# A change to a kernel

A Trainium2 kernel in raw Bass. Each change is traced through the code before it is run; then its result is given, and at the end why.

## The inputs

From the reference program:

~~~python
D_MODEL = 1024
BATCH = 1
SEQ = 256
DEPTH = 1
CHUNK = 64
Q_BLOCK = 128
ATT_HEADS = 8
ATT_HEAD_DIM = 64
ATT_WIDTH = ATT_HEADS * ATT_HEAD_DIM
IDX_HEADS = 8
IDX_DIM = 64
TOPK_MAX = 256
REL_BUCKETS = 32
REL_MAX_DIST = 1024
CONV_CH = 512
CONV_WIDTH = 31
N_BRANCH = 2
PEER_HEADS = 8
N_KEYS = 128
N_EXPERTS = N_KEYS * N_KEYS
PEER_QDIM = 256
PEER_HALF = PEER_QDIM // 2
PEER_TOPK = 16
PEER_TOKEN_BLOCK = 128
PLE_DIM = 256
EPS = 1e-6
IN_WIDTHS = (ATT_WIDTH, ATT_WIDTH, ATT_WIDTH, IDX_HEADS * IDX_DIM, IDX_DIM, IDX_HEADS, 2 * CONV_CH, N_BRANCH * D_MODEL)
IN_TOTAL = 3 * ATT_WIDTH + IDX_HEADS * IDX_DIM + IDX_DIM + IDX_HEADS + 2 * CONV_CH + N_BRANCH * D_MODEL
CTX_LEN = 256
GRID_W = 64
D_MIX = D_MODEL
D_CONV = D_MIX // 2
D_RWKV = D_MIX - D_CONV
RWKV_HEAD = 64
RWKV_HEADS = D_RWKV // RWKV_HEAD
W_LORA = 64
A_LORA = 64
G_LORA = 128
N_DIR = 2
D_FF = ((8 * D_MODEL // 3 + 127) // 128) * 128
PROJ = 3 * D_CONV + 3 * D_RWKV + W_LORA + A_LORA + G_LORA
def setup_inputs(seed=0):
    out = dict(first_inputs(seed))
    for name, value in second_inputs(seed + 1).items():
        if name != "x":
            out[name + "_2"] = value
    return out
def setup_inputs(seed=0):
    import zlib
    import numpy as np
    out = dict(_drawn_inputs(seed))
    spreads = {}
    factors = {'rel_bias': 3.026,
     'b_gate': 5.868,
     'q_norm_g': 3.935,
     'k_norm_g': 4.287,
     'conv_ln_b': 3.869,
     'ple_norm_g': 6.212,
     'ctx_2': 8.0,
     'c_ctx_2': 8.0,
     'ada_b_2': 4.541,
     'rw_w0_2': 3.631,
     'rw_w_up_2': 8.0,
     'rw_a0_2': 2.868,
     'rw_k_k_2': 24.172,
     'rw_k_a_2': 8.0,
     'rw_ln_g_2': 5.931,
     'rw_ln_b_2': 64.0,
     'ffn_conv_b_2': 40.77,
     'norm2_g_2': 3.113}
    for name, (base, spread) in spreads.items():
        noise = np.random.default_rng([zlib.crc32(name.encode()), seed]).standard_normal(out[name].shape)
        drawn = base * np.exp(spread * noise) if base else spread * noise
        out[name] = __import__('jax').numpy.asarray(drawn.astype(out[name].dtype))
    for name, factor in factors.items():
        out[name] = (out[name] * factor).astype(out[name].dtype)
    return out
~~~

## The kernel

This version passes the check below. Parts that the changes do not touch are left out, as marked.

~~~python
from contextlib import ExitStack
import math
import numpy as np
import concourse.bass as bass
from concourse import mybir
F32 = mybir.dt.float32
U32 = mybir.dt.uint32
ALU = mybir.AluOpType
ACT = mybir.ActivationFunctionType
AX_X = mybir.AxisListType.X
P = 128
T = 256
TB = T // P
D = 1024
DC = D // P
# ... lines 16 to 19 left out
CC = CONV_CH // P
# ... lines 21 to 23 left out
PH, NK, PK = 8, 128, 16
NSEL = PH * PK
QUARTERS = 4
# ... lines 27 to 43 left out
QUADS, QP = 4, 32
ADA_SLOTS = 4
WSLOTS = 2
ARENA = 35488
# ... lines 48 to 108 left out
def weight_tiles(dram):
# ... lines 110 to 112 left out
    def part(w, k0, kc, c0, n, at=0):
# ... lines 114 to 150 left out
def build(nc, dram, out_dram):
# ... lines 152 to 154 left out
    tile_at = {name: i for i, (name, _, _) in enumerate(tiles)}
    with ExitStack() as ctx:
        sems = {}
        def S(name):
            if name not in sems:
                sems[name] = ctx.enter_context(nc.semaphore(name))
            return sems[name]
# ... lines 162 to 165 left out
        class Steps:
            def __init__(self, eng, name):
                self.eng, self.sem, self.n = eng, S(name), 0
            def run(self, ins):
                ins.then_inc(self.sem, 1)
                self.n += 1
            def settle(self, behind=0):
                if self.n > behind:
                    self.eng.wait_ge(self.sem, self.n - behind)
            def link(self, ins):
                self.run(ins)
                self.settle()
# ... lines 178 to 185 left out
        modT = sb("mod", [P, 6 * DC, 2])
        scaleT = sb("mod_scale", [P, 3, DC])
        onemka = sb("onemka", [P, RC])
        arena = sb("arena", [P, ARENA])
        def K(name, p=P):
            at, n = KC[name]
            return const[0:p, at:at + n]
        def C(name, i=0, n=1):
            at = SC[name][0] + i
            return small[:, at:at + n]
        PS = whole(ctx.enter_context(nc.psum_tensor("psum", [P, 8, 512], F32)), [P, 8, 512])
        G = [PS[:, 2 * i:2 * i + 2, :].rearrange("p i n -> p (i n)") for i in range(2)]
        AUX = PS[:, 4:8, :]
        class Region:
            def __init__(self, at=0):
                self.at = at
            def take(self, n, dt=F32):
                a = arena[:, self.at:self.at + n]
                self.at += n
                assert self.at <= ARENA, self.at
                return a if dt == F32 else a.bitcast(dt)
# ... lines 207 to 209 left out
        sg = chunks(CC)
# ... lines 211 to 238 left out
        onehot = biasm[0:REL_BUCKETS, 3 * P:6 * P]
        relb = biasm[0:REL_BUCKETS, 6 * P:6 * P + AH]
# ... lines 241 to 247 stand in the diff
        dots, gelu, acts = [r.take(RING).rearrange("p (g n) -> p g n", n=GROUP) for _ in range(3)]
        diag = r.take(RING * QP).rearrange("p (g n) -> p g n", g=RING)
        rows = r.take(RING * 2 * D).rearrange("p (g n) -> p g n", g=RING)
        high = r.take(2 * D).rearrange("p (g n) -> p g n", g=2)
        quad_ring = ring[:, tile_at["ple_proj0"] % WSLOTS, 1024:4096].rearrange("p (g n) -> p g n", g=QUADS - 1)
# ... lines 253 to 256 left out
        gatebc = Region(after_mod).take(2 * D).rearrange("p (g n) -> p g n", g=2)
# ... lines 258 to 286 left out
        def scan_memory(full, r, free, beside=None):
# ... lines 288 to 322 left out
        class Split(Region):
            def take(self, n, dt=F32):
                if self.at < after_rows < self.at + n:
                    self.at = hold
                return Region.take(self, n, dt)
        r = Split(0)
        gup = r.take(512)
        x_m = scan_memory(True, r, [r.take(1024), r.take(1024)])
        cb = r.take(1024).rearrange("p (c t) -> p c t", c=RC)
# ... lines 332 to 337 stand in the diff
        facc = r.take(4 * T).rearrange("p (i t) -> p i t", i=4)
        fsil = r.take(4 * T).rearrange("p (i t) -> p i t", i=4)
        fgbc = r.take(D)
        assert r.at <= after_rows
        quad_last = Region(ctx_end).take(D)
# ... lines 343 to 346 left out
        x_m.tiles = ("x_k", "x_lora", "x_v")
        x_m.wide = [AUX[:, 2 * i:2 * i + 2, :].rearrange("p i n -> p (i n)") for i in range(2)]
        x_m.roots = x_m.wide[0]
        x_back = Scan()
        x_back.full, x_back.tiles, x_back.wide = x_m.full, x_m.tiles, x_m.wide
# ... lines 352 to 356 left out
        slot = [ring[:, tile_at[name] % WSLOTS, :].rearrange("p (i n) -> p i n", i=4) for name in ("x_cx", "x_cb")]
# ... lines 358 to 364 left out
        x_m.apart, ctx_m.apart, x_back.apart = False, False, True
# ... lines 366 to 368 left out
        def bc(ap, *shape):
            while len(ap.shape) < len(shape):
                ap = ap.unsqueeze(len(ap.shape))
            return ap.to_broadcast(list(shape))
        n_parts = [0, 0]
        landed_at = []
        for i, (_, _, parts) in enumerate(tiles):
# ... lines 376 to 397 left out
        def pe_tile(pe, name, buffer=True):
            i = tile_at[name]
            _, width, parts = tiles[i]
# ... lines 401 to 449 left out
        def act_norm(act, tag, src, dst, col, ready=(), gain=False):
# ... lines 451 to 456 left out
            nc.scalar.activation(stat[:, col + 2:col + 4], stat[:, col:col + 2], ACT.Sqrt, scale=1.0 / D,
                                 bias=K("eps")).then_inc(S("norm_root"), 1)
# ... lines 459 to 462 left out
        def dve_norm(dve, steps, tag, src, dst, col, gain=None, ready=()):
# ... lines 464 to 470 left out
            for b in range(TB) if gain is not None else (1,):
# ... lines 472 to 474 left out
                else:
                    ins = nc.vector.scalar_tensor_tensor(dst[:, b, :], src[:, b, :], r_, gain, ALU.mult, ALU.mult)
# ... lines 477 to 493 left out
        def copy_turned(eng, tag, banks, gain, shift, dst, odd, which=None):
# ... lines 495 to 512 left out
        ROOT_COLS = dict(n1=0, n2=8, n3=16, n4=32, n5=40, n6=48)
# ... lines 514 to 538 left out
        def act_squares(act, tag, b, i=None, junk=None):
            src = halves_of(xres, b, i)
            at = 1024 if b else 512
            junk = normed_flat[:, at:at + src.shape[-1]] if junk is None else junk
            nc.scalar.activation(junk, src, ACT.Square, accum_out=square_sum(tag, b, i or 0)).then_inc(S("norm_act"), 1)
# ... lines 544 to 548 left out
        def act_root(act, tag, b, whole_sum=False):
# ... lines 550 to 562 left out
            nc.scalar.activation(root_of(tag, b), square_sum(tag, b, 0 if whole_sum else 1), ACT.Sqrt, scale=1.0 / D,
                                 bias=bias).then_inc(S("norm_act"), 1)
# ... lines 565 to 568 left out
        def dve_squares(dve, tag, junk, i=1):
# ... lines 570 to 579 left out
                nc.vector.tensor_scalar(norm_diag[:, b, :], K("ident"), root_of(tag, b), None, ALU.mult).then_inc(
                    S("norm_dve"), 1)
# ... lines 582 to 615 left out
        def copy_chunks(eng, tag, gain, shift, odd):
            for c in range(odd, DC, 2):
# ... lines 618 to 624 left out
                else:
                    ins = nc.scalar.activation(actT[:, c, :], ps, ACT.Identity, scale=gain(c),
                                               bias=shift(c) if shift else 0.0)
# ... lines 628 to 636 left out
            pe_norm_tile(pe, "n1", "glu_g")
# ... lines 638 to 723 left out
                pe_tokens(pe, f"mix_out{i}", mixT)
        def act_first(act):
# ... lines 726 to 732 stand in the diff
            act_root(act, "n1", 1, whole_sum=True)
            act.wait_ge(S("small_in"), 16)
            copy_chunks(act, "n1", lambda c: C("attn_g", c), None, 0)
            act.wait_ge(S("c_in"), 16)
            nc.scalar.activation(silu_c, silu_c, ACT.Silu).then_inc(S("silu_c"), 1)
            act.wait_ge(S("const_rest"), 16)
            nc.scalar.activation(sg, feat(product(act, "glu_g")), ACT.Sigmoid).then_inc(freed("glu_g"), 1)
            for g, name in enumerate(("q", "k")):
                nc.scalar.copy(qk[:, 2 * g:2 * g + 2, :], toks(product(act, name))).then_inc(freed(name), 1)
            act.wait_ge(freed("k"), tile_at["k"] // 2 + 1)
            act.wait_ge(freed("q"), tile_at["q"] // 2 + 1)
            nc.scalar.activation(qksq, qk, ACT.Square).then_inc(S("qk_sq"), 1)
            nc.scalar.copy(vtok, toks(product(act, "v"))).then_inc(freed("v"), 1)
            act.wait_ge(S("toep_pe"), 1)
            nc.scalar.copy(toep, AUX[:, :, :].rearrange("p i (h t) -> p (i h) t", h=2)).then_inc(S("toep_cp"), 1)
            act.wait_ge(S("qk_ss"), 1)
            nc.scalar.activation(qks, qks, ACT.Sqrt, scale=1.0 / HD, bias=K("eps")).then_inc(S("qk_rt"), 1)
            nc.scalar.copy(qiT, feat(product(act, "qi"))).then_inc(freed("qi"), 1)
            out = product(act, "kiwi")
            nc.scalar.copy(kiT, out[:, 0:T])
            nc.scalar.copy(wi, out[:, 512:512 + TB * AH].rearrange("p (b n) -> p b n", b=TB)).then_inc(freed("kiwi"), 1)
            act.wait_ge(freed("kiwi"), tile_at["kiwi"] // 2 + 1)
            act.wait_ge(freed("qi"), tile_at["qi"] // 2 + 1)
            act.sem_inc(S("qi_cp"), 2)
            act.wait_ge(S("qk_t"), 1)
            nc.scalar.activation(qT, AUX[:, 0:2, :].rearrange("p i (c t) -> p (i c) t", t=T), ACT.Copy,
                                 scale=C("q_g")).then_inc(S("qT_cp"), 1)
# ... lines 760 to 765 left out
            def gates_of(i):
                ps = feat(product(act, f"gate{i}"))
                for c in range(4):
                    ins = nc.scalar.activation(gates[:, 4 * i + c, :], ps[:, c, :], ACT.Sigmoid,
                                               bias=C("b_gate", 4 * i + c))
                ins.then_inc(freed(f"gate{i}"), 1)
            gates_of(0)
# ... lines 773 to 779 stand in the diff
                                     bias=C("conv_ln_b", c)).then_inc(S("cvT_ok"), 1)
            for b in range(TB):
# ... lines 782 to 787 left out
                nc.scalar.copy(prT[:, 0:m, :], AUX[:, 0:m // 4, :].rearrange("p i (h t) -> p (i h) t", t=P)).then_inc(
                    S("pt_cp"), 1)
                act.wait_ge(S("av_pe"), b + 1)
                nc.scalar.copy(attT[:, :, b * P:(b + 1) * P],
                               AUX[:, 0, :].rearrange("p (c t) -> p c t", c=4)).then_inc(S("av_cp"), 1)
        def dve_first(dve, st):
# ... lines 794 to 801 left out
            mod = dve_modulation(dve, st)
# ... lines 803 to 807 left out
            dve.wait_ge(freed("glu_g"), tile_at["glu_g"] // 2 + 1)
            nc.vector.tensor_tensor(upad[:, :, TAPS - 1:], ps, sg, ALU.mult).then_inc(freed("glu_a"), 1)
# ... lines 810 to 833 left out
            for b in range(TB):
# ... lines 835 to 839 left out
                for s_ in range(1, AH):
                    w = wi[:, b, HEAD[s_]:HEAD[s_] + 1]
                    ins = nc.vector.scalar_tensor_tensor(score[:, 0:n], logit[:, s_, 0:n], w, score[:, 0:n],
# ... lines 843 to 914 left out
        def wait_freed(eng, name):
            eng.wait_ge(freed(name), tile_at[name] // 2 + 1)
        CONST_HEAD = KC["flip"][0]
        def sp_start(sp):
            sp.dma_start(xres, dram["x"].rearrange("(b p) d -> p b d", p=P)).then_inc(S("x_in"), 16)
            sp.dma_start(const[:, 0:CONST_HEAD], dram["const"][:, 0:CONST_HEAD]).then_inc(S("const_in"), 16)
            sp.dma_start(small[:, :], dram["small"]).then_inc(S("small_in"), 16)
        def pool_first(pool):
            pool.dma_start(relb, dram["rel_bias"]).then_inc(S("rel_in"), 16)
            pool.dma_start(onehot, dram["onehot"]).then_inc(S("rel_in"), 16)
# ... lines 925 to 928 left out
            pool.dma_start(toepf.rearrange("p (s t) -> p s t", s=AH), overlap).then_inc(S("rel_in"), 16)
            pool.dma_start(keysT, dram["keysT"]).then_inc(S("keys_in"), 16)
# ... lines 931 to 960 stand in the diff
        GROUPS = PER_TURN * TURNS
        SUMS = AUX[:, 0:2, :]
        SUM_READS = 3
        assert TURNS * RING == NSEL and RING % QUADS == 0 and GROUP * 2 == QUADS
        def rows_ahead(b, t, g):
            return t * RING + (NSEL * b + g * GROUP)
        def turn_slots(b, t, first=0, count=RING):
# ... lines 968 to 970 left out
        SELECT_PIECES = 10
        SELECT_EVERY = 8
# ... lines 973 to 1061 left out
        def act_queries(act):
# ... lines 1063 to 1071 left out
            copy_chunks(act, "n2", lambda c: C("ffn_g", c), None, 0)
            act.wait_ge(S("norm_dve"), norm_at("dve", "n2", "row1"))
            act.dma_start(normed_rows.rearrange("(b p) d -> p b d", p=P), normed).then_inc(S("normed_out"), 16)
# ... lines 1075 to 1081 stand in the diff
                    act.wait_ge(S("chunk_pe"), chunks_before("n2") + DC)
                    for half in range(2):
                        act_quad_tokens(act, half)
            for _ in act_select(act, 0, 0):
# ... lines 1086 to 1088 left out
        def act_query(act, i):
            nc.scalar.copy(qpT[:, 4 * i:4 * i + 4, :], feat(product(act, f"peer_q{i}"))).then_inc(freed(f"peer_q{i}"), 1)
        def act_scores(act, i):
            for b in range(TB):
                act.wait_ge(S("sc_pe"), TB * i + b + 1)
                nc.scalar.copy(sc[b][:, 4 * i:4 * i + 4, :],
                               AUX[:, score_bank(i, b), :].rearrange("p (g n) -> p g n", n=P)).then_inc(S("sc_cp"), 1)
# ... lines 1096 to 1110 left out
        def dve_queries(dve, st, mod):
# ... lines 1112 to 1115 left out
            copy_chunks(dve, "n2", lambda c: C("ffn_g", c), None, 1)
            dve.wait_ge(S("gbc_in"), 16)
            dve.wait_ge(S("chunk_pe"), chunks_before("n2") + DC)
            for b in range(TB):
                nc.vector.scalar_tensor_tensor(normed[:, b, :], xres[:, b, :], root_of("n2", b), gbc,
# ... lines 1121 to 1137 stand in the diff
            heads = range(quarter * PH // QUARTERS, (quarter + 1) * PH // QUARTERS)
            n_h = len(heads)
# ... lines 1140 to 1272 left out
        def pe_group(pe, b, t, g, count):
            pe.wait_ge(S("diag_ok"), rows_ahead(b, t, g) + count)
            for i in range(2):
                for k, pos, n, filled in turn_slots(b, t, g * GROUP, count):
                    first = isinstance(t, int) and t == 0 and k < QUADS
# ... lines 1278 to 1282 left out
        def groups_of_rows(eng, group, b, first, last):
            while first < last:
# ... lines 1285 to 1288 left out
                else:
# ... lines 1290 to 1295 left out
                    first = PER_TURN * end
# ... lines 1297 to 1304 left out
        def dve_rows_out(dve, b):
            dve.wait_ge(S("row_used"), NSEL * (b + 1))
# ... lines 1307 to 1314 left out
        def act_ple(act):
# ... lines 1316 to 1318 left out
            act_squares(act, "n3", 1, 0)
            act_first_half(act, "n3")
# ... lines 1321 to 1326 stand in the diff
            nc.scalar.activation(halves_of(sgate, 0, 1), toks(half_product(act, "ple_gate1", 0))[:, 0, :],
                                 ACT.Sigmoid).then_inc(S("ple_sig"), 1)
            act.wait_ge(S("ple_ok"), 1)
            for b in range(TB):
                act_squares(act, "n4", b, 0)
# ... lines 1332 to 1337 left out
        def dve_ple(dve, st):
            dve.wait_ge(S("sums_read"), SUM_READS * TB)
# ... lines 1340 to 1345 stand in the diff
            nc.vector.tensor_tensor(xres[:, :, cols], xres[:, :, cols], sgate[:, :, cols],
                                    ALU.add).then_inc(S("ple_ok"), 1)
            for b in range(TB):
# ... lines 1349 to 1351 left out
                    dve.wait_ge(S("ple_sig"), 1)
                g, x = halves_of(sgate, b, 1), halves_of(xres, b, 1)
# ... lines 1354 to 1360 stand in the diff
            act.wait_ge(S("dots_ok"), GROUPS)
            act_load(act, "pT", pT, dram["pT"].rearrange("(k p) t -> p k t", p=P))
        def act_ple_proj(act):
            for i in range(2):
# ... lines 1365 to 1390 stand in the diff
            act_load(sp, "lora", loraup, dram["lora_up"].rearrange("d p n -> p d n"))
            sp.wait_ge(S("sc_pe"), QUARTERS * TB)
            act_load(sp, "ctx", ctok, dram["ctx"].rearrange("(b p) d -> p b d", p=P))
        def act_ctx_norm(act):
            act_norm(act, "nc", ctok, cnormed, 24, ready=[("act_load", act_loaded("ctx"))])
        def dve_ctx_norm(dve, st):
            dve_norm(dve, st, "nc", ctok, cnormed, 24, ready=[("act_load", act_loaded("ctx"))])
        def modulated(norm):
            g, first, n, _ = NORMS[norm]
# ... lines 1400 to 1473 left out
        def dve_scan_common(dve, st, m, t):
            wait_freed(dve, m.tiles[0])
            if not m.full:
                product(dve, "ctx_lora")
            for c in range(RC):
                st.run(nc.vector.tensor_scalar(m.kk[:, c, :], m.k[:, c, :], C("k_k", c), None, ALU.mult))
            st.settle()
            nc.vector.tensor_tensor(m.e, m.kk, m.kk, ALU.mult).then_inc(S(t + "sq_kk"), 1)
            yield
            dve.wait_ge(S(t + "kk_pe"), 1)
            nc.vector.tensor_scalar(per_head, m.roots[:, 0:16], float(HD), 1e-24, ALU.mult, ALU.max).then_inc(S(t + "kk_dve"), 1)
            yield
            yield
            dve.wait_ge(S(t + "kk_rt"), 1)
            nc.vector.reciprocal(per_head, per_head).then_inc(S(t + "kk_dve"), 1)
            yield
            dve.wait_ge(S(t + "kk_pe"), 2)
            nc.vector.tensor_tensor(m.kk, m.kk, feat(m.roots), ALU.mult).then_inc(S(t + "kk_dve"), 1)
            dve.wait_ge(S(t + "kk_dve"), 3)
            dve.wait_ge(S(t + "vt_cp"), 1)
            yield
# ... lines 1495 to 1530 left out
        def act_direction(act, m, t, d):
# ... lines 1532 to 1544 left out
            for c in range(RC):
                ins = nc.scalar.activation(m.kd[:, c, :], m.b[:, c, :], ACT.Identity, scale=C("k_a", c),
                                           bias=onemka[:, c:c + 1])
# ... lines 1548 to 1563 left out
        def dve_direction(dve, st, m, t, d):
# ... lines 1565 to 1579 left out
            ins = nc.vector.tensor_tensor(by_chunk(m.y), bc(m.pc, P, RC * NCH, CH), by_chunk(m.cum), ALU.subtract)
            if d:
                st.link(ins)
                yield STEP
                ins = nc.vector.tensor_tensor(m.cum, m.y, m.L, ALU.add)
# ... lines 1585 to 1627 left out
        def pe_pair(pe, m, t, d, j):
            full, pair = m.full, 2 * d + j
# ... lines 1630 to 1648 left out
            row = lambda a: lambda g, c, q: a[half[g], q, chunk[c]]
# ... lines 1650 to 1700 left out
        def act_pair(act, m, t, d, j):
            full, pair = m.full, 2 * d + j
            sv_ = Solve(act, full)
            bk = banks_of(full)
            if pair:
                sv_.wait("pe", pair - 1, sv_.events["pe"][-1])
# ... lines 1707 to 1709 left out
            nc.scalar.copy(m.sX[:, :, :, 0:HD], m.atok[:, j, :].rearrange("p (q g n) -> p g q n", q=RC, g=2)).then_inc(
                sv_.sem("act"), 1)
            yield
            sv_.wait("pe", pair, "BV")
            nc.scalar.copy(m.sX[:, :, :, HD:P], heads_of(bk[2], 256)).then_inc(sv_.sem("act"), 1)
            for n in range(SOLVE_LEVELS - 1):
                if n == 1:
                    sv_.wait("dve", pair, "V0")
                if n < SOLVE_LEVELS - 2:
                    sv_.wait("pe", pair, f"ST{n}")
                    nc.scalar.copy(m.sAT[:, (n + 1) % 2], heads_of(bk[0], 0)).then_inc(sv_.sem("act"), 1)
                sv_.wait("pe", pair, f"S{n}")
                nc.scalar.copy(m.sA[:, (n + 1) % 2], heads_of(bk[1], 0)).then_inc(sv_.sem("act"), 1)
                yield
            yield
            sv_.wait("pe", pair, "X")
# ... lines 1726 to 1731 stand in the diff
            full, pair = m.full, 2 * d + j
            sv_ = Solve(dve, full)
            bk = banks_of(full)
            tj = slice(j * P, (j + 1) * P)
            each = lambda name: K(name).unsqueeze(1).unsqueeze(1).to_broadcast([P, 2, RC, CH])
            over_t, over_s, with_diag, minus = [each(x) for x in masks_of(d)]
            for event, dst, bank, mask in (("A", m.sA[:, 0], 1, over_s), ("AT", m.sAT[:, 0], 0, over_t),
                                           ("B", m.sB, 2, over_t)):
                sv_.wait("pe", pair, event)
                nc.vector.tensor_tensor(dst, heads_of(bk[bank], 0), mask, ALU.mult).then_inc(sv_.sem("dve"), 1)
            sv_.wait("dve", pair, "AT")
            nc.vector.tensor_tensor(m.sV, each("ident2"), m.sAT[:, 0], ALU.subtract).then_inc(sv_.sem("dve"), 1)
            if full:
                sv_.wait("pe", pair, "H")
# ... lines 1746 to 1749 left out
            for n in range(1, SOLVE_LEVELS):
                sv_.wait("pe", pair, f"V{n}")
                sv_.wait("dve", pair, f"V{n - 1}")
                nc.vector.tensor_tensor(m.sV, m.sV, heads_of(bk[2], 0), ALU.add).then_inc(sv_.sem("dve"), 1)
                yield
            sv_.wait("pe", pair, "X")
            nc.vector.tensor_copy(m.sX[:, 0], four_of(bk[1][:, 0, :])).then_inc(sv_.sem("dve"), 1)
            yield
            sv_.wait("pe", pair, "M")
            dst = by_chunks(m.MT, d, j)
            nc.vector.tensor_tensor(dst, dst, heads_of(PS[:, 0:2, :], 0), ALU.add).then_inc(sv_.sem("dve"), 1)
            if full:
# ... lines 1762 to 1769 left out
                else:
                    ins = nc.vector.tensor_tensor(dst, dst, src, ALU.add)
# ... lines 1772 to 1781 left out
        def pe_chain(pe, m, t):
            sv_ = Solve(pe, m.full)
            sv_.wait("dve", 3, sv_.events["dve"][-1])
            sv_.wait("act", 3, sv_.events["act"][-1])
            for step in range(NCH):
                for d in range(2):
                    pe.wait_ge(S(t + "hist"), 2 * step + d if step else 1)
                    for q in range(RC):
                        for g in range(2):
                            part = slice(64 * g, 64 * g + 64)
                            mm = nc.tensor.matmul(G[d][part, q * HD:(q + 1) * HD], m.MT[part, d, q, chunk_of(d, step), :],
                                                  m.hist[part, step % m.states, d, q, :], start=True, stop=True)
                            if q == RC - 1:
                                mm.then_inc(S(t + "chain"), 1)
                yield
# ... lines 1797 to 1830 left out
                        mm = nc.tensor.transpose(aux[2 + i % 2][:, at:at + P], cnormed[:, b, c * P:(c + 1) * P], K("ident"))
# ... lines 1832 to 1847 left out
        def act_ctx_in(act):
            act.wait_ge(S("mod_ok"), 1)
            act.wait_ge(S("tile_done"), tile_at["peer_q3"] + 1)
            gain, shift = modulated("ctx")
# ... lines 1852 to 1870 left out
        def dve_ctx_in(dve, st):
            dve.wait_ge(S("tile_done"), tile_at["peer_q3"] + 1)
            gain, shift = modulated("ctx")
# ... lines 1874 to 1879 left out
        def all_of(steps):
            for _ in steps:
                pass
# ... lines 1883 to 1928 left out
        def act_x_in(act):
            act_root(act, "n4", 0)
            act_root(act, "n4", 1)
            gain, shift = modulated("x1")
            copy_chunks(act, "n4", gain, shift, 0)
            def take(name, dst):
                nc.scalar.copy(dst, feat(product(act, name))).then_inc(freed(name), 1)
# ... lines 1936 to 1941 left out
            nc.scalar.copy(x_m.vtok, toks(x_m.wide[1])).then_inc(S("xvt_cp"), 1)
# ... lines 1943 to 1945 left out
            take("x_r", x_m.r)
            next(direction)
            take("x_cc", ucc[:, :, 1:T + 1])
            all_of(direction)
# ... lines 1950 to 1974 stand in the diff
                for c in range(RC):
                    w, src = C("short_w", 3 * c + tap), ucc[:, c, tap:tap + T]
                    st.settle(RC - 1)
# ... lines 1978 to 1985 left out
        def pe_y(pe):
            m = x_m
            pe.wait_ge(S("xhist"), 1 + 2 * NCH)
            for q in range(RC):
                for c in range(NCH):
                    at = q * T + c * CH
                    for d in range(2):
                        for g in range(2):
                            part = slice(64 * g, 64 * g + 64)
                            mm = nc.tensor.matmul(G[g][part, at:at + CH], m.hist[part, chunk_of(d, c), d, q, :],
                                                  m.Q[part, d, c // 2, q, (c % 2) * CH:(c % 2 + 1) * CH],
                                                  start=(d == 0), stop=(d == 1))
                            if q == RC - 1 and c == NCH - 1 and d == 1:
                                mm.then_inc(S("y_pe"), 1)
# ... lines 2000 to 2005 stand in the diff
            for c in range(RC):
                mm = nc.tensor.matmul(AUX[:, 2 + c // 2, (c % 2) * T:(c % 2 + 1) * T], gup[:, c * P:(c + 1) * P],
                                      x_m.lora[:, 1, :], start=True, stop=True)
# ... lines 2009 to 2026 left out
        def head_means(dst, src, name):
            flat = src.rearrange("p c t -> p (c t)")
            for i in range(2):
                mm = nc.tensor.matmul(dst[i], K("head_mean"), flat[:, 512 * i:512 * (i + 1)], start=True, stop=True)
# ... lines 2031 to 2037 stand in the diff
        def dve_bonus(st):
            m = x_m
            for c in range(RC):
                ins = nc.vector.scalar_tensor_tensor(m.x[:, c, :], m.r[:, c, :], C("r_k", c), m.k[:, c, :],
# ... lines 2042 to 2044 left out
        def act_y(act):
            act.wait_ge(S("gn_var"), 1)
            nc.scalar.activation(per_head, GV[:, 0:16], ACT.Sqrt, bias=K("gn_eps")).then_inc(S("gn_rt"), 1)
        def dve_y(dve, st):
            m = x_m
            for g in range(2):
                part = slice(64 * g, 64 * g + 64)
# ... lines 2052 to 2054 left out
            dve.sem_inc(S("y_dve"), 1)
# ... lines 2056 to 2072 left out
            st.settle()
            dve.wait_ge(S("heads_pe"), 3)
            nc.vector.tensor_tensor(mixed2[:, RC:, :], m.yT, AUX[:, 2:4, :].rearrange("p i (c t) -> p (i c) t", t=T),
# ... lines 2076 to 2082 stand in the diff
                                    gatebc[:, gate_:gate_ + 1, cols].to_broadcast([P, TB, 512]),
                                    ALU.mult).then_inc(freed(f"{name}0"), 1)
# ... lines 2085 to 2087 left out
            for b in range(TB):
                ins = nc.vector.tensor_tensor(tmp[:, b, :], toks(half_product(dve, f"{name}1", b))[:, b, :],
# ... lines 2090 to 2097 left out
        def pe_ff(pe):
# ... lines 2099 to 2105 left out
            for i in range(n_tiles - 2):
                w, _ = pe_tile(pe, f"down{i}", buffer=False)
# ... lines 2108 to 2114 left out
            late = []
            for i in (n_tiles - 2, n_tiles - 1):
                w, _ = pe_tile(pe, f"down{i}", buffer=False)
# ... lines 2118 to 2126 left out
        def act_ff(act):
# ... lines 2128 to 2135 left out
            gain, shift = modulated("x2")
# ... lines 2137 to 2139 left out
            for i in range(FC // 2):
# ... lines 2141 to 2148 left out
                for c in range(2):
                    nc.scalar.activation(fsil[:, at + c, :], facc[:, at + c, :], ACT.Silu,
                                         bias=C("ffn_b", 2 * i + c)).then_inc(S("fsil_ok"), 1)
        def dve_ff(dve, st):
# ... lines 2153 to 2155 left out
            gain, shift = modulated("x2")
# ... lines 2157 to 2159 left out
            for i in range(FC // 2):
# ... lines 2161 to 2179 left out
                ins = nc.vector.tensor_tensor(ffT[:, 2 * i:2 * i + 2, :], fsil[:, at:at + 2, :],
# ... lines 2181 to 2184 left out
        def dve_end(dve, st):
            def part(n, y, tmp, g, x):
# ... lines 2187 to 2218 left out
        def stage(pe=None, act=None, dve=None, pieces=1):
            order.append(("stage", dict(pe=pe, act=act, dve=dve), pieces))
        def scan_stages(m, t):
# ... lines 2222 to 2229 left out
            def direction(d):
                return dict(pe=lambda e: in_turns(pe_direction(e, m, t, d), (1, 0, 0, 0, 0, 0, 1, 0, 2)),
                            act=lambda e: in_turns(act_direction(e, m, t, d), (1, 1, 1, 2, 2, 0, 3, 0, 1)),
                            dve=lambda e, st: in_turns(dve_direction(e, st, m, t, d), (1, 1, 2, 1 + d, 2, 2, 2, 1, 1)),
                            pieces=9)
# ... lines 2235 to 2241 left out
        def select_stage(b, quarter):
            return dict(pe=lambda pe: pe_select(pe, b, quarter), act=lambda act: act_select(act, b, quarter), dve=lambda dve, st: dve_select(dve, st, b, quarter),
                        pieces=SELECT_PIECES)
        stage(pe=pe_project)
        stage(pe=pe_attention)
        stage(pe=pe_mix, act=act_first)
        stage(pe=pe_queries, act=act_queries, dve=lambda dve, st: dve_queries(dve, st, dve_first(dve, st)))
        stage(dve=select_stage(0, 0)["dve"])
        beside = [select_stage(b, q) for b in range(TB) for q in range(QUARTERS) if b or q]
        n_first = len(beside)
        pieces = [[] for _ in range(SELECT_EVERY * (n_first - 1) + SELECT_PIECES)]
# ... lines 2253 to 2259 left out
        early.append(dict(pe=pe_quads, act=act_quads, pieces=QUADS))
        turn = SELECT_EVERY * (SPREAD_BEFORE - 2) + SELECT_PIECES
        for f in early:
# ... lines 2263 to 2265 left out
            beside.append(f)
        assert turn <= len(pieces)
        for k in range(QUARTERS + 1):
            pieces[k].append((len(beside), k))
# ... lines 2270 to 2276 stand in the diff
                    pieces[-1].append((i, k))
                else:
                    pieces.append([(i, k)])
            pieces += [[]] * f.get("rest", 0)
        n_groups = TB * GROUPS
        pieces[GROUPS + 4].append((len(beside), 0))
        beside.append(dict(act=act_ple_load, pieces=1))
        pieces[-1].append((len(beside), 0))
        beside.append(dict(act=act_block0_squares, pieces=1))
        assert len(pieces) < n_groups, len(pieces)
        order.append(("beside", beside, pieces))
        stage(pe=pe_ple, act=act_ple, dve=dve_ple)
        stage(pe=pe_x_in, act=act_x_in, dve=dve_x_in)
        last = 2 + SOLVE_LEVELS
        for j, act_at, dve_at in ((0, range(5, last + 1), range(0, 6)), (1, range(0, 1), range(2, last + 1))):
            stage(pe=lambda pe, j=j: pe_pair(pe, x_m, "x", 0, j),
                  act=lambda act, j=j, at=act_at: woven(act_pair(act, x_m, "x", 0, j), back["act"], at),
                  dve=lambda dve, st, j=j, at=dve_at: woven(dve_pair(dve, st, x_m, "x", 0, j), back["dve"], at))
        stage(pe=lambda pe: back["pe"], act=lambda act: back["act"], dve=lambda dve, st: back["dve"])
# ... lines 2296 to 2302 stand in the diff
        def run_order(engine, call, rows_of, rows_end):
            for kind, *what in order:
                if kind == "stage":
                    functions, _ = what
# ... lines 2307 to 2310 left out
                beside, pieces = what
# ... lines 2312 to 2315 left out
                while turn < n_groups:
                    b, first = divmod(turn, GROUPS)
# ... lines 2318 to 2342 left out
        def _(sp):
# ... lines 2344 to 2347 left out
        def _(pe):
            run_order("pe", lambda f: f(pe), lambda b, i, j: pe_rows(pe, b, i, j), lambda b: None)
        @block.scalar
        def _(act):
            run_order("act", lambda f: f(act), lambda b, i, j: groups_of_rows(act, act_group, b, i, j), lambda b: None)
        @block.vector
        def _(dve):
            st = Steps(dve, "dve_steps")
            run_order("dve", lambda f: f(dve, st), lambda b, i, j: groups_of_rows(dve, dve_group, b, i, j),
                      lambda b: dve_rows_out(dve, b))
        @block.gpsimd
# ... lines 2359 to 2364 stand in the diff
    a = {k: np.ascontiguousarray(v) for k, v in inputs.items()}
    def cols(v):
# ... lines 2367 to 2414 left out
    dram = {k: nc.dram_tensor("in_" + k, v.shape, F32, kind="ExternalInput").ap() for k, v in arrays.items()}
# ... lines 2416 to 2419 left out
~~~

## The check

Each version is built for the chip and then run in the instruction-level simulator with its race detector on. The run must end, and the outputs must be finite and agree with the reference within bounds. A version can fail by a data race, a semaphore race, a deadlock, NaN or inf, wrong values, a read of memory that it has not written, or a refusal by the build. The simulator fills memory that was never written with NaN and refuses most reads of bytes that still belong to an earlier tile.

## Change 1, to the kernel above

~~~diff
--- before.py
+++ after.py
@@ -241,7 +241,7 @@
         adaw = r.take(ADA_SLOTS * D).rearrange("p (i k) -> p i k", i=ADA_SLOTS)
         assert r.at <= ARENA - 3072
         silu_c = normed
-        silu_0 = sg.rearrange("p c t -> p (c t)")
+        junk_0 = sg.rearrange("p c t -> p (c t)")
         r = Region()
         eidx = r.take(TB * NSEL, U32).rearrange("p (b n) -> p b n", b=TB)
         gate = r.take(TB * NSEL).rearrange("p (b n) -> p b n", b=TB)
@@ -332,6 +332,8 @@
         ucc = r.take(RC * (T + 2)).rearrange("p (c t) -> p c t", c=RC)
         mixed2 = actT
         x_end = r.at
+        late_w = arena[:, 8192:8192 + ADA_SLOTS * D].rearrange("p (i k) -> p i k", i=ADA_SLOTS)
+        late_c = Region(x_end).take(D)
         r = Region(0)
         ffT = r.take(FC * T).rearrange("p (c t) -> p c t", c=FC)
         img = r.take(4 * (GR + 2) * (GW + 2)).rearrange("p (i y x) -> p i y x", i=4, y=GR + 2)
@@ -726,7 +728,7 @@
             act.wait_ge(S("const_in"), 16)
             act_function("n1", ACT.Sqrt)
             act.wait_ge(S("x_in"), 16)
-            act_squares(act, "n1", 0, junk=silu_0)
+            act_squares(act, "n1", 0, junk=junk_0)
             act.wait_ge(S("rel_pe"), 1)
             nc.scalar.copy(hbias, AUX[0:AH, 0, 0:3 * P]).then_inc(S("rel_cp"), 1)
             act_root(act, "n1", 0, whole_sum=True)
@@ -773,7 +775,6 @@
             gates_of(1)
             act.wait_ge(S("cv_pe"), 2)
             nc.scalar.activation(lnr, AUX[:, 1, 0:T], ACT.Sqrt, bias=K("eps")).then_inc(S("cv_rt"), 1)
-            nc.scalar.copy(silu_0, silu_c[:, 0, :]).then_inc(S("silu_c"), 1)
             act.wait_ge(S("cv_dve"), 3)
             for c in range(CC):
                 nc.scalar.activation(cvT[:, c, :], ycv[:, c, :], ACT.Silu, scale=C("conv_ln_g", c),
@@ -931,30 +932,55 @@
             pool.dma_start(gbc, dram["ffn_norm_g"].partition_broadcast(P)).then_inc(S("gbc_in"), 16)
             pool.wait_ge(S("chunk_pe"), DC)
             pool.dma_start(silu_c.rearrange("p n k -> p (n k)"), dram["cc"].partition_broadcast(P)).then_inc(S("c_in"), 16)
-            for j in range(6 * DC):
+            pool_modulation(pool, range(2 * DC), adaw)
+        def pool_modulation(pool, which, slots):
+            for j in which:
                 if j >= ADA_SLOTS:
                     pool.wait_ge(S("ada_used"), j - ADA_SLOTS + 1)
-                pool.dma_start(adaw[:, j % ADA_SLOTS, :], dram["ada_wT"][j * P:(j + 1) * P, :]).then_inc(
+                pool.dma_start(slots[:, j % ADA_SLOTS, :], dram["ada_wT"][j * P:(j + 1) * P, :]).then_inc(
                     S(f"ada_in{j % ADA_SLOTS}"), 16)
+        def pool_late(pool):
+            pool.wait_ge(S("row_used"), TB * NSEL)
+            pool.dma_start(late_c, dram["cc"][0:D].partition_broadcast(P)).then_inc(S("c_in"), 16)
+            pool_modulation(pool, range(2 * DC, 6 * DC), late_w)
         def dve_modulation(dve, st):
             dve.wait_ge(S("silu_c"), 1)
-            for j in range(6 * DC):
-                if j == 2 * DC:
-                    dve.wait_ge(S("silu_c"), 2)
+            for j in range(2 * DC):
                 slot = j % ADA_SLOTS
                 dve.wait_ge(S(f"ada_in{slot}"), 16 * (j // ADA_SLOTS + 1))
-                both = j < 2 * DC
-                for n in range(2 if both else 1):
+                for n in range(2):
                     rest = (1.0, 0.0, ALU.mult, ALU.add, modT[:, j, n:n + 1])
-                    w, c = adaw[:, slot, :], silu_c[:, n, :] if both else silu_0
-                    if n == both:
+                    w, c = adaw[:, slot, :], silu_c[:, n, :]
+                    if n:
                         nc.vector.tensor_tensor_reduce(w, w, c, *rest).then_inc(S("ada_used"), 1)
                     else:
                         product_ = mixT[:, 4 * (j % 2):4 * (j % 2) + 4, :].rearrange("p c t -> p (c t)")
                         st.settle(1)
                         st.run(nc.vector.tensor_tensor_reduce(product_, w, c, *rest))
                     yield
+        def dve_late_modulation(dve, st):
+            dve.wait_ge(S("silu_c"), 2)
+            for j in range(2 * DC, 6 * DC):
+                slot = j % ADA_SLOTS
+                dve.wait_ge(S(f"ada_in{slot}"), 16 * (j // ADA_SLOTS + 1))
+                w = late_w[:, slot, :]
+                nc.vector.tensor_tensor_reduce(w, w, late_c, 1.0, 0.0, ALU.mult, ALU.add,
+                                               modT[:, j, 0:1]).then_inc(S("ada_used"), 1)
+                yield
+            dve.wait_ge(S("ada_used"), 6 * DC)
+            dve_scales(dve, st, slice(2 * DC, 6 * DC), 1, ("x2",))
+            yield
+        def dve_scales(dve, st, part, n, norms):
+            dst = modT[:, part, 0:n]
+            bias = C("ada_b", part.start, part.stop - part.start)
+            st.link(nc.vector.tensor_tensor(dst, dst, bc(bias, P, part.stop - part.start, n), ALU.add))
+            for norm in norms:
+                g, first, n, gain = NORMS[norm]
+                ins = nc.vector.scalar_tensor_tensor(scaleT[:, g, :], modT[:, first + DC:first + 2 * DC, n], 1.0,
+                                                     C(gain, 0, DC), ALU.add, ALU.mult)
+            ins.then_inc(S("mod_ok"), 1)
         normed_rows = nc.dram_tensor("normed_rows", (T, D), F32, kind="Internal").ap()
+        gate_vec = nc.dram_tensor("gate_rows", (2, D), F32, kind="Internal").ap()
         scratch = nc.dram_tensor("bias_rows", (AH, 3 * P), F32, kind="Internal").ap()
         PER_TURN = RING // GROUP
         TURNS = NSEL // RING
@@ -1075,7 +1101,7 @@
             for i in range(QUARTERS - 2):
                 act_query(act, i)
                 if i == 0:
-                    act.wait_ge(S("ada_used"), 6 * DC)
+                    act.wait_ge(S("ada_used"), 2 * DC)
                 act_scores(act, i)
                 if i == 0:
                     act.wait_ge(S("normed_out"), 16)
@@ -1121,17 +1147,9 @@
                                                ALU.mult, ALU.mult).then_inc(S("norm_dve"), 1)
             for _ in mod:
                 pass
-            dve.wait_ge(S("ada_used"), 6 * DC)
+            dve.wait_ge(S("ada_used"), 2 * DC)
             st.settle()
-            for part, n in ((slice(0, 2 * DC), 2), (slice(2 * DC, 6 * DC), 1)):
-                dst = modT[:, part, 0:n]
-                bias = C("ada_b", part.start, part.stop - part.start)
-                st.run(nc.vector.tensor_tensor(dst, dst, bc(bias, P, part.stop - part.start, n), ALU.add))
-            st.settle()
-            for g, first, n, gain in NORMS.values():
-                ins = nc.vector.scalar_tensor_tensor(scaleT[:, g, :], modT[:, first + DC:first + 2 * DC, n], 1.0,
-                                                     C(gain, 0, DC), ALU.add, ALU.mult)
-            ins.then_inc(S("mod_ok"), 1)
+            dve_scales(dve, st, slice(0, 2 * DC), 2, ("x1", "ctx"))
             st.run(nc.vector.tensor_scalar(onemka, C("k_a", 0, RC), -1.0, 1.0, ALU.mult, ALU.add))
             st.settle()
         def dve_select(dve, st, b, quarter):
@@ -1321,6 +1339,8 @@
             act_root(act, "n3", 0, whole_sum=True)
             act_root(act, "n3", 1)
             copy_chunks(act, "n3", lambda c: C("ple_g", c), None, 0)
+            act.wait_ge(S("c_in"), 32)
+            nc.scalar.activation(late_c, late_c, ACT.Silu).then_inc(S("silu_c"), 1)
             act_function("ple", ACT.Sigmoid)
             nc.scalar.activation(sgate[:, :, 0:512], toks(product(act, "ple_gate0")), ACT.Sigmoid).then_inc(
                 freed("ple_gate0"), 1)
@@ -1340,6 +1360,8 @@
             dve_squares(dve, "n3", normed_flat[:, 0:512])
             dve_diagonals(dve, "n3")
             copy_chunks(dve, "n3", lambda c: C("ple_g", c), None, 1)
+            late["mod"] = dve_late_modulation(dve, st)
+            late_dots(8)
             cols = slice(0, 512)
             wait_freed(dve, "ple_gate0")
             st.link(nc.vector.tensor_tensor(sgate[:, :, cols], pproj[:, :, cols], sgate[:, :, cols], ALU.mult))
@@ -1354,7 +1376,6 @@
                 st.link(nc.vector.tensor_tensor(g, halves_of(pproj, b, 1), g, ALU.mult))
                 nc.vector.tensor_tensor(x, x, g, ALU.add).then_inc(S("ple_ok"), 1)
         def pe_ple(pe):
-            pe.wait_ge(S("gatebc_ok"), 2)
             pe_norm_tile(pe, "n3", "ple_gate0", tokens=True)
             pe_tokens(pe, "ple_gate1", actT)
         def act_ple_load(act):
@@ -1365,26 +1386,12 @@
                 nc.scalar.copy(pproj[:, :, 512 * i:512 * (i + 1)], toks(product(act, f"ple_proj{i}"))).then_inc(
                     freed(f"ple_proj{i}"), 1)
                 yield
-            for g in range(2):
-                act.wait_ge(S("gatebc_pe"), g + 1)
-                nc.scalar.copy(gatebc[:, g, :], gate_bank(g)).then_inc(S("gatebc_ok"), 1)
-                yield
         def pe_ple_proj(pe):
             pe.wait_ge(S("cdone"), 1)
             pe.wait_ge(S("act_load"), act_loaded("pT"))
             for i in range(2):
                 pe_tokens(pe, f"ple_proj{i}", pT)
                 yield
-            pe.wait_ge(S("mod_ok"), 1)
-            for g, first in enumerate((2 * DC, 5 * DC)):
-                wait_freed(pe, f"ple_proj{g}")
-                for c in range(DC):
-                    mm = nc.tensor.matmul(gate_bank(g)[:, c * P:(c + 1) * P],
-                                          modT[:, first + c, 0:1].to_broadcast([P, P]), K("ident"), start=True, stop=True)
-                mm.then_inc(S("gatebc_pe"), 1)
-                yield
-        def gate_bank(g):
-            return G[tile_at[f"ple_proj{g}"] % 2]
         NORMS = dict(x1=(0, 0, 0, "norm1_g"), ctx=(1, 0, 1, "norm1_g"), x2=(2, 3 * DC, 0, "norm2_g"))
         def sp_ctx(sp):
             wait_freed(sp, "mix_out1")
@@ -1726,6 +1733,8 @@
             nc.scalar.copy(m.sX[:, 1], four_of(bk[1][:, 1, :])).then_inc(sv_.sem("act"), 1)
             yield
             sv_.wait("dve", pair, "M")
+            if full and pair == 0:
+                act.wait_ge(S("ada_used"), 6 * DC)
             nc.scalar.copy(by_chunks(m.N, d, j), heads_of(PS[:, 0:2, :], 256)).then_inc(sv_.sem("act"), 1)
             yield
         def dve_pair(dve, st, m, t, d, j):
@@ -1950,25 +1959,33 @@
             next(back["act"])
             take("x_cb", cb)
             act_load(act, "gup", gup, dram["g_up"])
+        late = {}
+        def late_dots(n):
+            for _ in range(n):
+                next(late["mod"], None)
         def dve_x_in(dve, st):
             dve.wait_ge(S("ple_ok"), 3)
             dve_squares(dve, "n4", normed_flat[:, 0:512])
             dve_diagonals(dve, "n4")
             gain, shift = modulated("x1")
             copy_chunks(dve, "n4", gain, shift, 1)
+            late_dots(6)
             st.run(nc.vector.memset(ucc[:, :, 0:1], 0.0))
             st.run(nc.vector.memset(ucc[:, :, T + 1:T + 2], 0.0))
-            all_of(dve_scan_common(dve, st, x_m, "x"))
+            for _ in dve_scan_common(dve, st, x_m, "x"):
+                late_dots(3)
             direction = whole_pieces(dve_direction(dve, st, x_m, "x", 0))
             back["dve"] = dve_direction(dve, st, x_back, "x", 1)
             for _ in range(3):
                 next(direction)
+                late_dots(2)
             ps = feat(product(dve, "x_cx"))
             wait_freed(dve, "x_cc")
             u = ucc[:, :, 1:T + 1]
             nc.vector.tensor_tensor(u, u, ps, ALU.mult).then_inc(freed("x_cx"), 1)
             wait_freed(dve, "x_cx")
             all_of(direction)
+            all_of(late["mod"])
             st.settle()
             acc = x_m.yT
             for tap in (0, 1, 2):
@@ -2000,6 +2017,7 @@
             pe.wait_ge(S("y_dve"), RC)
             head_means([aux[2], aux[3]], x_m.x, "heads_pe")
             pe.wait_ge(S("y_dve"), RC + 1)
+            pe.wait_ge(S("gates_turned"), 2)
             head_means([aux[0], aux[1]], m.yT, "heads_pe")
             pe.wait_ge(S("act_load"), act_loaded("gup"))
             pe.wait_ge(S("y_dve"), RC + 2)
@@ -2031,7 +2049,21 @@
             mm.then_inc(S(name), 1)
         GV = G[1 - tile_at["rw_out0"] % 2]
         def pe_chain_x(pe):
-            all_of(pe_chain(pe, x_m, "x"))
+            steps = pe_chain(pe, x_m, "x")
+            next(steps)
+            pe.wait_ge(S("mod_ok"), 2)
+            nc.tensor.transpose(AUX[0:4 * DC, 0, 0:P], modT[:, 2 * DC:6 * DC, 0], K("ident")).then_inc(S("gates_turned"), 1)
+            all_of(steps)
+        def act_gates(act):
+            act.wait_ge(S("gates_turned"), 1)
+            nc.scalar.copy(late_c[0:4 * DC, 0:P], AUX[0:4 * DC, 0, 0:P]).then_inc(S("gates_turned"), 1)
+            act.wait_ge(S("gates_turned"), 2)
+            for g, row in enumerate((0, 3 * DC)):
+                act.dma_start(gate_vec[g].rearrange("(c p) -> c p", p=P), late_c[row:row + DC, 0:P]).then_inc(
+                    S("gate_io"), 16)
+            act.wait_ge(S("gate_io"), 32)
+            act.dma_start(gatebc.rearrange("p g n -> p (g n)"),
+                          gate_vec.rearrange("g n -> (g n)").partition_broadcast(P)).then_inc(S("gate_io"), 16)
         def dve_chain_x(dve, st):
             m = x_m
             all_of(dve_chain(dve, st, m, "x"))
@@ -2076,7 +2108,7 @@
                                     ALU.mult).then_inc(S("rw_ok"), 1)
             add_gated(dve, st, "rw_out", 0, [m.cum, m.L])
         def add_gated(dve, st, name, gate_, temps):
-            dve.wait_ge(S("gatebc_ok"), 2)
+            dve.wait_ge(S("gate_io"), 48)
             tmp = temps[0].rearrange("p c t -> p (c t)").rearrange("p (b n) -> p b n", b=TB)
             cols = slice(0, 512)
             nc.vector.tensor_tensor(tmp, toks(product(dve, f"{name}0")),
@@ -2270,7 +2302,7 @@
         beside.append(dict(pe=pe_late_queries, act=act_late_queries, pieces=QUARTERS + 1))
         n_first = len(beside)
         beside += scan
-        beside += [dict(pe=pe_ple_proj, act=act_ple_proj, pieces=4)]
+        beside += [dict(pe=pe_ple_proj, act=act_ple_proj, pieces=2)]
         for i, f in enumerate(beside[n_first:], n_first):
             for k in range(f["pieces"]):
                 if k in f.get("joined", ()):
@@ -2296,7 +2328,7 @@
         for j in range(TB):
             stage(pe=lambda pe, j=j: pe_pair(pe, x_back, "x", 1, j), act=lambda act, j=j: act_pair(act, x_back, "x", 1, j),
                   dve=lambda dve, st, j=j: woven(dve_pair(dve, st, x_back, "x", 1, j), dve_bonus(st), range(2, 2 + RC) if j == 0 else ()))
-        stage(pe=pe_chain_x, dve=dve_chain_x)
+        stage(pe=pe_chain_x, act=act_gates, dve=dve_chain_x)
         stage(pe=pe_y, act=act_y, dve=dve_y)
         stage(pe=pe_ff, act=act_ff, dve=dve_ff)
         stage(act=act_end, dve=dve_end)
@@ -2359,6 +2391,7 @@
         def _(pool):
             pool_first(pool)
             pool_rows(pool)
+            pool_late(pool)
 def kernel(**inputs):
     from concourse import bacc
     from concourse.bass_utils import run_bass_kernel_spmd
~~~

### Trace

1. Hunks in order.
- `silu_0` is renamed `junk_0`, still `sg`; `act_first`'s junk operand follows.
- `late_w` is arena columns 8192 to 12287 (4 slots of 1024); `late_c` is 1024 columns from `x_end`.
- The copy of `silu_c[:, 0, :]` into `silu_0`, which made `silu_c` 2, goes.
- Pool modulation splits: j 0..15 into `adaw`, j 16..47 into `late_w` after `row_used`.
- `dve_modulation` keeps j 0..15; `dve_late_modulation` takes 16..47; `dve_scales` increments `mod_ok` twice in all. DRAM `gate_vec` is new.
- `ada_used` waits in `act_queries` and `dve_queries` drop from 48 to 16.
- `act_ple` gets a Silu of `late_c`; `dve_ple` and `dve_x_in` get `late_dots`.
- The PE broadcast of the gates and the `gatebc_*` semaphores go; pieces go 4 to 2.
- `act_pair` waits `ada_used` 48 at pair 0.
- `pe_chain_x` transposes into AUX bank 0; `act_gates` passes it through DRAM into `gatebc`; `pe_y` waits `gates_turned` 2; `add_gated` waits `gate_io` 48.

2. Early modulation. For j=0..15, the n=1 product carries `ada_used`, so 16 is reached once. Pool waits j-3 before slot reuse, as before. Does lowering the waits from 48 to 16 expose `adaw`? Its last write is j=15, and `ada_used` 16 comes after the product that uses it. Every user of `adaw` is covered.

3. `dve_queries` writes `normed`, which is `silu_c`, before `for _ in mod`. Could early products read overwritten bytes? Products j<16 come first in both generators, and the interleaving in `dve_first` is not altered by a printed line. The early products are therefore as far along as in the passing order, where j<16 also read `silu_c`. The generator now has 32 yields rather than 64; a bare `next(mod)` past 32 would raise an exception, but those lines are left out and nothing printed shows one.

4. `dve_scales`. First call: part 0..15, n=2, bias [P,16] widened to [P,16,2]; `st.link` settles before the scale reads. `x1` and `ctx` use columns 8..15, all in this part. Second call: part 16..47, n=1, `x2` reads 32..39. Rebinding `n` in the loop comes after its last use as a width. `mod_ok` becomes 1, then 2; `act_ctx_in` needs 1 only.

5. Late stream counts. Each slot's semaphore stands at 64 after j=15. j=16 uses slot 0 and waits 80; pool adds 16 to reach it. j=17..19 use slots 1..3. j=20 waits at the pool for `ada_used` 17, which is the product of j=16. A middle trip, j=32: slot 0, 144, with pool gated at 29. Last, j=47: slot 3, 192, gated at 44. The final DVE wait is 48 = 16+32. Each refill follows the instruction that read and wrote that slot.

6. Start of the late stream. Pool waits `row_used` 256, loads `late_c`, `c_in` goes 16 to 32; ACT had long passed 16. ACT waits 32, runs Silu, `silu_c` reaches 2, and DVE's first late product waits 2. Can it cycle? `row_used` comes from the row work, already finished by that stage; ACT needs no DVE late product before the Silu. The DVE's `late_dots(8)` needs j=16..23, which pool feeds as counted. No loop.

7. Generator consumption. 32 product yields plus one for the scales make 33. `late_dots` uses a default, and after `all_of` nothing of it is left before any pair stage. `late` is filled in `dve_ple` before `dve_x_in`; the list `late` in `pe_ff` is local.

8. `late_w` against scan memory. Rows may occupy it earlier; PE's `row_used` follows `diag_ok`, hence the dot products that read the rows. Later, does the x scan write there too early? ACT's N copy waits DVE event M, which follows `all_of(late["mod"])`, and also `ada_used` 48. DVE's own pair writes come after its wait on 48. ACT writes other scan tiles (`x_m.r`, `vtok`, `ucc`) while products run; their columns are left out, so no overlap can be shown. The same holds for what sits at `x_end`; `take` asserts that it ends within ARENA.

9. Removed gate broadcast. `gate_bank` used the G pair of `ple_proj`; the removed wait on `gatebc_ok` in `pe_ple` guarded those banks against `ple_gate` tiles. Reuse now rests on `freed("ple_proj{i}")`, incremented by the ACT copies. Two yields each match the new `pieces=2`. Shortening the list keeps `len(pieces) < n_groups`; index `GROUPS + 4` still needs a long enough list, whose construction is partly omitted.

10. The transpose. Input `modT[:, 16:48, 0]` is [128,32], step 2; output is [32,128] fp32 in AUX bank 0, under one 2 KiB bank, with a 128-column identity. PE waits `mod_ok` 2. Is bank 0 of AUX still being read? `next(steps)` has executed the waits on the last DVE and ACT events of pair 3, and the chain itself uses G, banks 0 to 3. The Trainium skill's PSUM page calls simultaneous use of one bank and quadrant by two engines an error. ACT's copy waits `gates_turned` 1, and PE's next printed write to `aux[0]` waits 2. That closes both directions.

11. Gate rows. Rows 0..7 are `modT` 16..23 and rows 24..31 are 40..47, the old `2 * DC` and `5 * DC`. The PSUM copy starts at partition 0. ACT waits 2 for its own copy before the DMAs. Is `late_c` still read by a product? `mod_ok` 2 follows the last product, so no.

12. DRAM round trip. The skill's DMA page says two DMAs on one engine are not ordered. Both row stores add to `gate_io` 32, waited in full before the broadcast; only 32 means both landed. `add_gated` waits 48. Sizes: 2 x 8 x 128 floats out, 2048 per partition in. `gatebc` had its region before, so a later write does not claim new space.

13. Visibility of `x2` scales. ACT in `act_ff` had only `mod_ok` 1 printed. It now follows `gates_turned` 1, raised by a transpose after PE's wait for `mod_ok` 2. DVE gets the same order through `gate_io` 48. The question closes.

14. Weighing. Counts, shapes and semaphore chains all hold. The riskiest new access is `late_w` in scan memory during `x_in`; the printed N copy is closed by `act.wait_ge(S("ada_used"), 6 * DC)`, while other tile placements are unseen. A race there would be the likeliest failure. The printed lines favour a pass.

Verdict before the run: it passes the check (chance of passing: 66 in 100).

### Result

The version passed the check. It also gave the right result on a Trainium2 chip.

## Why change 1 passed

A near version failed with a data race:

~~~text
PsumBankConflict: PSUM bank conflict (core 0): PE WRITE(psum) and the earlier Activation READ(psum) both use PSUM bank 4, partitions 0-31, and nothing orders them: the earlier instruction is Activation instruction #967 and engine PE is only synchronized with Activation instructions through #966.
Prior Instruction I-8379 : ACT TensorCopy wait:S[gates_turned]>=1 out=[dt.float32@arena_set+34096:[[35488, 32], [1, 128]]] in=[dt.float32@psum_set+2048:[[4096, 32], [1, 128]]]  update:S[gates_turned]++1
[cut]
~~~

From that version to this one:

~~~diff
--- before.py
+++ after.py
@@ -2018,4 +2018,5 @@
             head_means([aux[2], aux[3]], x_m.x, "heads_pe")
             pe.wait_ge(S("y_dve"), RC + 1)
+            pe.wait_ge(S("gates_turned"), 2)
             head_means([aux[0], aux[1]], m.yT, "heads_pe")
             pe.wait_ge(S("act_load"), act_loaded("gup"))
~~~

The exposed place is PSUM bank 4, which is AUX bank 0. `pe_chain_x` transposes `modT[:, 2 * DC:6 * DC, 0]` into `AUX[0:4 * DC, 0, 0:P]`, 32 partitions, and raises `gates_turned` to 1. `act_gates`, now run beside the chain, copies that bank out and raises it to 2. Later `pe_y` writes it again with `head_means([aux[0], aux[1]], m.yT, "heads_pe")`. PE's other printed wait there, `y_dve` at RC + 1, is raised by DVE and carries no order with the ACT copy.

The line `pe.wait_ge(S("gates_turned"), 2)` closes this. The semaphore cannot reach 2 early, because the ACT increment itself waits for 1.

The near version differs only by that line. Its message names Activation #967, waiting `S[gates_turned]>=1` and reading from `psum_set+2048`. With 512 columns a bank, that is bank 4, and the 32 rows are partitions 0-31. PE was synchronized only through #966, one instruction short. The PE instruction is cut from the message; it is likely the `head_means` write to `aux[0]`.

The deciding rule comes from the message and the PSUM page of the Trainium skill: two engines on one bank and quadrant must be ordered. The page also says the hardware does not stall a collision.

The trace in hindsight. The forecast was right. Step 10 decided it: it asked whether AUX bank 0 was still being read and closed the question with "PE's next printed write to `aux[0]` waits 2", the very line the near version lacks. Recounting agrees: slot waits 80, 144 and 192, pool gates 17, 29 and 44, 33 generator steps, `row_used` 256.

Step 8 rested on left-out tile placements for `late_w` and `late_c`, and on an unseen increment of `row_used`; step 3 rested on the left-out interleaving in `dve_first`. The pass settles those doubts for the checker, with no race and no exception from the generator. The chip gave the right result in its run. Step 10's reading of `aux[0]` as AUX bank 0 agrees with the bank in the message.

To carry over. When a change lets one engine copy out a PSUM bank in a stage where it did nothing before, find the next matmul into that bank and check that PE is ordered after the copy, by a wait on the copy's own increment or on one that carries order with the copy, not merely by another engine's progress that carries none.
